# A change to a kernel

A Trainium2 kernel in raw Bass. Each change is traced through the code before it is run; then its result is given, and at the end why.

## The inputs

From the reference program:

~~~python
D_MODEL = 2048
BATCH = 1
SEQ = 256
DEPTH = 1
N_MIXERS = 3
EXPAND = 2
D_INNER = EXPAND * D_MODEL
CHUNK = 128
A_GROUPS = 8
A_GROUP_DIM = D_INNER // A_GROUPS
B_GROUPS = 8
B_GROUP_DIM = D_INNER // B_GROUPS
POOL_WINDOWS = (2, 4, 8, 16)
C_GROUPS = len(POOL_WINDOWS)
C_GROUP_DIM = D_INNER // C_GROUPS
EPS = 1e-6
FOX_HEADS = 8
FOX_HD = 128
FOX_WIDTH = FOX_HEADS * FOX_HD
Q_BLOCK = 128
MLSTM_HEADS = 4
MLSTM_DQK = 128
MLSTM_DV = 256
MLSTM_QK_WIDTH = MLSTM_HEADS * MLSTM_DQK
MLSTM_V_WIDTH = MLSTM_HEADS * MLSTM_DV
MLSTM_CHUNK = 64
D_FF = 5632
CONV_W = 3
OFF_FQ = 0
OFF_FK = OFF_FQ + FOX_WIDTH
OFF_FV = OFF_FK + FOX_WIDTH
OFF_FF = OFF_FV + FOX_WIDTH
OFF_MQ = OFF_FF + FOX_HEADS
OFF_MK = OFF_MQ + MLSTM_QK_WIDTH
OFF_MV = OFF_MK + MLSTM_QK_WIDTH
OFF_MO = OFF_MV + MLSTM_V_WIDTH
OFF_MI = OFF_MO + MLSTM_V_WIDTH
OFF_MF = OFF_MI + MLSTM_HEADS
OFF_GA = OFF_MF + MLSTM_HEADS
OFF_GM = OFF_GA + D_MODEL
D_IN = OFF_GM + D_MODEL
_drawn_inputs = setup_inputs
def setup_inputs(seed=0):
    out = dict(first_inputs(seed))
    for name, value in second_inputs(seed + 1).items():
        if name != "x":
            out[name + "_2"] = value
    return out
def setup_inputs(seed=0):
    import zlib
    import numpy as np
    out = dict(_drawn_inputs(seed))
    spreads = {}
    factors = {'a_v_gain': 4.802,
     'q_norm_g_2': 3.874,
     'k_norm_g_2': 3.06,
     'm_i_bias_2': 64.0,
     'conv_b_2': 4.084}
    for name, (base, spread) in spreads.items():
        noise = np.random.default_rng([zlib.crc32(name.encode()), seed]).standard_normal(out[name].shape)
        drawn = base * np.exp(spread * noise) if base else spread * noise
        out[name] = __import__('jax').numpy.asarray(drawn.astype(out[name].dtype))
    for name, factor in factors.items():
        out[name] = (out[name] * factor).astype(out[name].dtype)
    return out
~~~

## The kernel

This version passes the check below. Parts that the changes do not touch are left out, as marked.

~~~python
import concourse.bass as bass
from concourse import mybir
import numpy as np
from collections import namedtuple
P = 128
S = 256
D = 2048
E = 4096
FF = 5632
KD, KE, KF = D // P, E // P, FF // P
GROUPS = 8
HEADS = 8
# ... lines 13 to 15 left out
ROWS_PER_CHUNK = 2
CHUNK = ROWS_PER_CHUNK * COLS
CHUNK_ROWS = ROWS_PER_CHUNK * P
RING = 4
# ... lines 20 to 24 left out
FQ, FK, FV, FG, MQ, MK, MV, MO, MI, MF, GA, GM, END = (
# ... lines 26 to 40 left out
for _name, _counts in PHASES:
    FIRST_CHUNK[_name], FIRST_GROUP[_name] = _c, _g
    _c += sum(_counts)
# ... lines 44 to 47 left out
PARAMS = {}
_n = 0
for _name, _w in (("a_norm", KD), ("norm1", KD), ("norm2", KD), ("b_s", GROUPS),
                  ("conv0", 2 * KF), ("conv1", 2 * KF), ("conv2", 2 * KF), ("conv_b", 2 * KF),
                  ("q_norm", 1), ("k_norm", 1), ("m_norm", 2 * M_HEADS), ("gate_bias", 16)):
    PARAMS[_name] = (_n, _n + _w)
# ... lines 54 to 64 left out
FINAL_ROW_AT = (23, 27)
WIDE_STEPS = {
    "v": (((0, None), (1, None), (2, None), (3, None)),
          ((0, 3), (1, 2)),
          ((0, None), (1, 3), (2, None)),
          ((0, 2), (1, 3))),
# ... lines 71 to 83 stand in the diff
UG_ORDER = ((0, "C0"), (0, "C1"), (0, "C2"), (0, "C3"), (1, "C0"), 1, 5, (1, "C1"), (1, "C2"), (1, "C3"), 7, 6,
            (3, "C0"), (3, "C1"), 3, 2, 4, (3, "C2"), (3, "C3"))
UG_ITEMS = len(UG_ORDER)
UG_HALF_ENDS = (16, 18)
MID_TURN = 0
MID_PAIRED = ((1, "C0"), (1, "C1"), (1, "C2"), (1, "C3"), (2, "C0"), 1, 5, (2, "C1"), (2, "C2"), (2, "C3"), 7, 6,
              (3, "C0"), (3, "C1"), 2, 3, 4, (3, "C2"), (3, "C3"))
MID_SINGLE = ((1, "C0"), (1, "C1"), (2, "C0"), (2, "C1"), (3, "C0"), (3, "C1"), 1, (1, "C2"), 5, (1, "C3"),
              (2, "C2"), 7, (2, "C3"), 6, 2, 3, 4, (3, "C2"), (3, "C3"))
MID_EARLY = ((1, "C0"), (1, "C1"), (2, "C0"), 1, (2, "C1"), (3, "C0"), (3, "C1"), (1, "C2"), 5, (1, "C3"),
             (2, "C2"), 7, (2, "C3"), 6, 2, 3, 4, (3, "C2"), (3, "C3"))
MID_PLAIN = tuple((_t, f"C{2 * _h + _k}") for _h in range(2) for _t in range(4) for _k in range(2))
MID_ORDER = {"vv": (MID_PAIRED,) * 2,
# ... lines 97 to 99 left out
for _name, _orders in MID_ORDER.items():
    SLOTS[_name] = []
    for _g, _order in enumerate(_orders):
        _c = 16 * _g
        for _k in range(len(_order)):
            if _k in NO_SLOT[_order]:
                SLOTS[_name].append(None)
# ... lines 107 to 117 stand in the diff
    FIRST_ITEM[_name] = len(ITEMS)
    if _name == "ug":
        for _g in range(GROUPS):
            for _step in UG_ORDER if _g else UG_FIRST:
                if isinstance(_step, int):
                    ITEMS.append(Item("ug", _g, _step, UG_TURN, None, None))
                else:
                    _turn, _k = _step[0], int(_step[1][1])
                    ITEMS.append(Item("ug", _g, 0, _turn, _k // 2, 2 * _turn + _k % 2))
        continue
    if _name in MID_ORDER:
        for _g, _order in enumerate(MID_ORDER[_name]):
            for _step in _order:
                if isinstance(_step, int):
                    ITEMS.append(Item(_name, _g, _step, MID_TURN, None, None))
                else:
                    _turn, _k = _step[0], int(_step[1][1])
                    ITEMS.append(Item(_name, _g, 0, _turn, _k // 2, 2 * _turn + _k % 2))
        continue
    if _name not in WIDE_STEPS:
        ITEMS += [Item(_name, None, 0, None, None, _k) for _k in range(sum(_counts))]
# ... lines 139 to 145 stand in the diff
                else:
                    ITEMS.append(Item(_name, _g, _what, _by_products, None, None))
FIRST_ITEM["end"] = len(ITEMS)
ITEM_AT = {item: n for n, item in enumerate(ITEMS)}
def in_ring(item):
    return not item.product or item.phase in SPREAD and item.product in (3, 2)
CHUNK_ITEMS = [n for n, item in enumerate(ITEMS) if in_ring(item)]
CHUNK_COUNT = {n: c for c, n in enumerate(CHUNK_ITEMS)}
QUADS = [(item.phase, item.group, item.turn) for item in ITEMS if item.product == 1]
GROUPS_BY_PRODUCTS = list(dict.fromkeys(quad[:2] for quad in QUADS))
B11, B12, B22, B21 = range(4)
PRODUCT_OF = {1: B11, 5: B11, 7: B12, 6: B11, 3: B22, 4: B11, 2: B21}
NEXT_IN_PLACE = {7: B11, 3: B12, 4: B22, 2: B21}
UG_NEXT_IN_PLACE = {7: B12, 4: B11}
# ... lines 160 to 165 left out
GAIN_AT = {FIRST_ITEM["ug"] + (-24, -8, 29, 48, 67, 86, 105, 124)[i]: i for i in range(GROUPS)}
BLOCKS_AT = {FIRST_ITEM["vv"] - 5: ("vv", B11), FIRST_ITEM["vv"] - 4: ("vv", B12),
             FIRST_ITEM["side"] - 3: ("side", B12), FIRST_ITEM["side"] - 2: ("side", B11),
             FIRST_ITEM["side"] + 64: ("side", B11, 4), FIRST_ITEM["side"] + 65: ("side", B12, 4),
             FIRST_ITEM["ug"] - 6: ("ug", B11), FIRST_ITEM["ug"] - 5: ("ug", B12),
             FIRST_ITEM["v"] + 8: ("v", B11), FIRST_ITEM["v"] + 9: ("v", B12),
             FIRST_ITEM["v"] + 10: ("v", B22), FIRST_ITEM["v"] + 12: ("v", B21),
# ... lines 173 to 179 stand in the diff
             FIRST_ITEM["gm1"]: ("gm1", B22), FIRST_ITEM["gm1"] + 2: ("gm1", B21),
             FIRST_ITEM["out2"] - 2: ("out2", B11), FIRST_ITEM["out2"] - 1: ("out2", B12),
             FIRST_ITEM["out2"]: ("out2", B22), FIRST_ITEM["out2"] + 2: ("out2", B21)}
def items_of(phase):
    names = [name for name, _ in PHASES] + ["end"]
    return FIRST_ITEM[names[names.index(phase) + 1]] - FIRST_ITEM[phase]
# ... lines 186 to 189 left out
def last_by_products(phase, g):
    return [turn for name, group, turn in QUADS if (name, group) == (phase, g)][-1]
def quad_of(item):
    return QUADS.index((item.phase, item.group, item.turn))
def quads_ahead(phase):
    return sum(FIRST_ITEM[name] < FIRST_ITEM[phase] for name, _, _ in QUADS)
def next_in_place(item):
    if item.phase == "side" and item.group not in (0, 1):
        return None
    return (UG_NEXT_IN_PLACE if item.phase in SPREAD else NEXT_IN_PLACE).get(item.product)
def block_row(q, b):
    phase, g, turn = QUADS[q]
    return chunk_in_stream(phase, g, 1 if b in (B12, B22) else 0, 2 * turn + (1 if b in (B22, B21) else 0))
def loads_of_block(q, b):
    return sum(phase not in SPREAD or b in (B11, B12) for phase, _, _ in QUADS[:q + 1])
def spread_quads(q):
    return sum(phase in SPREAD for phase, _, _ in QUADS[:q + 1])
def mid_quads(phase, g):
    return sum(name in MID_ORDER and (FIRST_ITEM[name], group) < (FIRST_ITEM[phase], g) for name, group, _ in QUADS)
def item_at_slot(phase, c):
    return FIRST_ITEM[phase] + SLOTS[phase].index(c)
def own_banks(phase, g):
    if phase in ("ug", "vv"):
        return UG_OWN_BANK
    if phase == "side":
# ... lines 215 to 223 stand in the diff
def sums_ahead(phase):
    return sum(len(turns) for name, turns in SUM_TURNS.items() if FIRST_ITEM[name] < FIRST_ITEM[phase])
def own_ahead(phase, g=0):
    return sum((FIRST_ITEM[name], group) < (FIRST_ITEM[phase], g) for name, group in GROUPS_BY_PRODUCTS)
def banks_of(item):
# ... lines 229 to 232 left out
    return max(n for n, item in enumerate(ITEMS) if (item.phase, item.group) == (phase, g) and
               banks_of(item) & {2 * half, 2 * half + 1})
def stream_of(item):
    if item.product:
        return block_row(quad_of(item), PRODUCT_OF[item.product])
    if item.group is None:
# ... lines 239 to 242 left out
def group_of(phase, g):
    n = FIRST_GROUP[phase] + g
    if phase in WIDE:
        end = half_end(phase, g // 2, g % 2) + 1
    else:
        end = FIRST_ITEM[phase] + sum(COUNTS[phase][:g + 1])
    return n % 2, end, n // 2 + 1
FIRST_APART_HEADS = tuple(max(0, (SLOTS["side"][_n] - HEAD_AT) // 4)
                          for _n in (MID_SINGLE.index(1) + len(MID_PAIRED), MID_SINGLE.index(1) + len(MID_PAIRED + MID_SINGLE)))
# ... lines 252 to 257 left out
        self.engine, self.sem, self.done = engine, sem, 0
# ... lines 259 to 262 left out
def build(nc, x, x_tokens, stream, w_s, params, gain_rows, final_rows, gate_w, identity, consts, out):
    kib = 1024
# ... lines 265 to 341 left out
    vv = sb("vv", "y", 24 * kib, [P, 2, 2 * 1024])
# ... lines 343 to 347 left out
    for name, phase, groups, blocks, halves in (
            ("mv", "vv", (0, 1), (8, 12), (40, 44)), ("mq", "side", (0,), (8, 12), (40, 44)),
            ("mk", "side", (1, 2), (56, 60), (40, 44)), ("ma", "side", (4,), (8, 12), (56, 60))):
# ... lines 351 to 392 left out
    g_hi = sb("g_hi", "y", 64 * kib, [P, KD, S], F32R)
    g_lo = sb("g_lo", "y", 80 * kib, [P, KD, S], F32R)
    x2_junk = sb("x2_junk", "y", 40 * kib, [P, 2, COLS])
    f_hi = sb("f_hi", "y", 0, [P, KF, S], F32R)
    f_lo = sb("f_lo", "y", 44 * kib, [P, KF, S], F32R)
    cg = sb("cg", "y", 88 * kib, [P, 4, S])
# ... lines 399 to 406 stand in the diff
                     ("y", 88 * kib))
    by_phase = {"vv": mid_sums, "v": v_wide, "out1": out1_wide, "gm0": gm_wide, "gm1": gm_wide, "out2": out2_wide, "down": down_wide}
    u_sum = sb("u_sum", "mix", 4 * kib, [P, 4, S])
    def wide(phase, g):
        if phase in MID_ORDER:
            return mid_wide[phase, g]
        return gated[g] if phase == "ug" else by_phase[phase]
# ... lines 414 to 432 left out
    def param(name, k=0, n=1):
        a, _ = PARAMS[name]
# ... lines 435 to 438 left out
    X, SV = XS[:, 0:2, :], XS[:, 2:4, :]
# ... lines 440 to 444 left out
        def __init__(self):
            self.made = {}
        def __getitem__(self, name):
            if name not in self.made:
                self.made[name] = nc.alloc_semaphore(name)
            return self.made[name]
    sem = Sems()
    raw_full = [sem[f"raw_full{i}"] for i in range(RING)]
    block_full = [sem[f"block_full{b}"] for b in range(4)]
    hi_ready, lo_ready, mm_done = sem["hi_ready"], sem["lo_ready"], sem["mm_done"]
    group_read = [sem["group_read0"], sem["group_read1"]]
    def load_x(queue, n):
        at_b = slice(*X_PARTS[n])
        queue.dma_start(xf[:, at_b, :], x[:, at_b, :]).then_inc(sem[f"x_in{n}"], 16)
    def half_chunk(j):
        return slice(j * COLS, (j + 1) * COLS)
    def col_block(q):
# ... lines 462 to 465 left out
    with block:
        @block.sync
        def _(sp):
            sp.dma_start(raw[:, 0, half_chunk(0)], stream[0][:, half_chunk(0)]).then_inc(sem["first_half_in"], 16)
            sp.dma_start(raw[:, 0, half_chunk(1)], stream[0][:, half_chunk(1)]).then_inc(raw_full[0], 16)
            load_x(sp, 1)
            for c in (1, 2, 3):
                sp.dma_start(raw[:, c, :], stream[stream_of(ITEMS[c])]).then_inc(raw_full[c], 16)
                if c == 2:
                    load_x(sp, 2)
            def load_block(q, b):
# ... lines 477 to 491 stand in the diff
                if n in (0, 2):
                    load_x(sp, 3 + n // 2)
                if n == 4:
                    sp.dma_start(par[:, KD:N_PARAMS], params[:, KD:N_PARAMS]).then_inc(sem["params_in"], 16)
                if n in BLOCKS_AT:
                    phase, b, *of = BLOCKS_AT[n]
                    if phase == "side" and of == [4]:
                        sp.wait_ge(sem["scores_read"], HEADS)
                    if phase == "down":
                        sp.wait_ge(sem["f_lo_ready"], UP_TURNS)
                    if phase == "gm0":
                        sp.wait_ge(sem["am_lo_ready"], 4)
                    if phase == "out2" and b in (B22, B21):
                        sp.wait_ge(group_read[1], group_of("pa1", 1)[2])
                    if phase == "out1" and b in (B11, B12):
                        sp.wait_ge(sem["sv_ready"], GROUPS)
                    if phase == "out1" and b == B22:
# ... lines 509 to 515 stand in the diff
                        sp.wait_ge(sem["in_lo_ready"], 6)
                    if i >= 2:
                        sp.wait_ge(sem["sv_read"], i - 1)
                    sp.dma_start(gain_row[:, i % 2, :], gain_rows[i]).then_inc(sem[f"gain_in{i % 2}"], 16)
            sp.wait_ge(sem["out_ready"], 1)
            sp.dma_start(out[:, 0, col_block(3)], xw[:, 0, col_block(3)]).then_inc(sem["stored"], 16)
            sp.wait_ge(sem["out_ready"], 3)
            sp.dma_start(out[:, 1, last_half(1)], xw[:, 1, last_half(1)]).then_inc(sem["stored"], 16)
            sp.wait_ge(sem["stored"], 16 * 6)
        @block.tensor
        def _(pe):
# ... lines 527 to 542 left out
            def features(a_both, quads=None, before=0):
                def chunk(buf, slot, k, last):
                    if quads and k % 2 == 0:
                        pe.wait_ge(sem[quads], before + k // 2 + 1)
                    blocks = [(b, j) for b in range(4) for j in range(ROWS_PER_CHUNK)]
# ... lines 548 to 567 left out
                def two_chunks(g, k):
# ... lines 569 to 571 left out
                    blocks = [(b, j) for b in range(4) for j in range(ROWS_PER_CHUNK)]
# ... lines 573 to 585 left out
                    if not low_first:
                        for i in range(2):
                            pe.wait_ge(lo_ready, c + i + 1)
                            low_blocks(blocks, buf, (c + i) % RING, k + i, False).then_inc(mm_done, 1)
# ... lines 590 to 607 left out
            def opens(item, bank):
                key = (item.phase, item.group, bank)
                new = key not in opened
                if new:
                    opened.add(key)
                    _, _, read = group_of(item.phase, 2 * item.group + bank // 2)
# ... lines 614 to 618 left out
            def opens_mid(item):
                phase, g, p = item.phase, item.group, item.product
                ahead, copied, bank = own_ahead(phase, g), 2 * mid_quads(phase, g), own_banks(phase, g)
                if p == 1:
                    pe.wait_ge(sem["own_read"], ahead)
# ... lines 624 to 637 left out
                if before == 1:
                    pe.wait_ge(sem["p1_ready"], ahead + 1)
# ... lines 640 to 693 left out
            def wide_product(item, a_hi, a_lo, slot):
# ... lines 695 to 698 left out
                for j in range(2):
# ... lines 700 to 703 left out
                    else:
                        of = {5: 0, 6: 1, 7: 2, 3: 3}[p]
# ... lines 706 to 716 left out
            for n in range(items_of("v")):
# ... lines 718 to 724 left out
                elif item.product:
                    if item.product == 1:
                        pe.wait_ge(sem["sums_lo_ready"], sum_slot("v", item.turn) + 1)
# ... lines 728 to 731 left out
            def y_turned(i):
# ... lines 733 to 737 left out
                pe.wait_ge(sem["own_read"], own_ahead("ug", i + 1))
                blocks_turned(t2).then_inc(sem["y_turned"], 1)
            def spatial(i):
# ... lines 741 to 744 left out
                pe.wait_ge(sem["own_read"], own_ahead("ug", max(i, 1)))
# ... lines 746 to 760 left out
            def x_turned(n, of):
                pe.wait_ge(sem["xw_ready"], n + 1)
                if n in (0, 2):
                    pe.wait_ge(sem["own_read"], own_ahead("out1", n // 2 + 1))
                if n in (4, 6):
                    pe.wait_ge(sem["own_read"], own_ahead("out2", n // 2 - 1))
# ... lines 767 to 772 left out
                blocks_turned(of).then_inc(sem["x_turned"], 1)
            out1_second = product_item("out1", 1, 4, 1) - FIRST_ITEM["out1"] - 8
            for n in range(items_of("out1")):
# ... lines 776 to 778 left out
                if item.product:
                    if item.product == 1 and item.group == 0:
                        pe.wait_ge(sem["y_lo_ready"], GROUPS)
                        pe.wait_ge(sem["sv_read"], GROUPS)
                        pe.wait_ge(sem["sums_lo_ready"], sums_ahead("out1") + sum_slot("out1", item.turn) + 1)
# ... lines 784 to 797 left out
            for n in range(items_of("vv")):
# ... lines 799 to 804 left out
                if item.product == 5 and item.group == 0:
                    pe.wait_ge(sem["sums_lo_ready"], sums_ahead("vv") + 1)
# ... lines 807 to 838 left out
            def qk_turned(n):
# ... lines 840 to 848 left out
                blocks_turned(wide("side", n // 2).half[n % 2]).then_inc(sem["qk_turned"], 1)
            def scores(n):
# ... lines 851 to 862 left out
                for a, w, t in TILES:
                    to = X[:, n // HEADS, a:a + w]
# ... lines 865 to 867 left out
            def transposes(n):
# ... lines 869 to 873 left out
                if n in FIRST_APART_HEADS:
                    pe.wait_ge(sem["p1_ready"], own_ahead("side", 1 + FIRST_APART_HEADS.index(n)) + 1)
# ... lines 876 to 940 left out
            for p in range(2):
                gm, pa, pm = f"gm{p}", f"pa{p}", f"pm{p}"
                for n in range(items_of(gm)):
# ... lines 944 to 946 left out
                    if item.product:
                        if item.product == 1 and p == 0:
                            pe.wait_ge(sem["m_done"], M_HEADS)
                            pe.wait_ge(sem["sums_lo_ready"], sums_ahead("gm0") + sum_slot("gm0", item.turn) + 1)
# ... lines 951 to 967 left out
            for n in range(items_of("out2")):
# ... lines 969 to 971 left out
                if item.product:
                    if item.product == 1 and item.group == 0:
                        pe.wait_ge(sem["merged_lo_ready"], 4)
                        pe.wait_ge(sem["sums_lo_ready"], sums_ahead("out2") + 1)
# ... lines 976 to 1006 left out
            for n in range(items_of("down")):
                at_item = FIRST_ITEM["down"] + n
                item = ITEMS[at_item]
                pe.wait_ge(lo_ready, at_item + 1)
                if item.product:
                    if item.product == 1 and item.group == 0:
                        pe.wait_ge(group_read[1], group_of("up", 2 * UP_TURNS - 1)[2])
                    if item.product == 1:
                        pe.wait_ge(sem["sums_lo_ready"], sums_ahead("down") + sum_slot("down", item.turn) + 1)
# ... lines 1016 to 1022 left out
        def _(act):
            activation = nc.scalar.activation
            steps = Steps(act, sem["act_step"])
            def high_of_chunk(n):
                item = ITEMS[n]
                if not in_ring(item):
                    b, q = PRODUCT_OF[item.product], quad_of(item)
# ... lines 1030 to 1036 stand in the diff
                else:
                    c = CHUNK_COUNT[n]
                    of = raw[:, c % RING, :]
                    act.wait_ge(raw_full[c % RING], 16 * (c // RING + 1))
                if n >= RING:
                    act.wait_ge(mm_done, n - RING + 1)
                activation(w_hi[:, n % RING, :], of[:], ACT.Copy).then_inc(hi_ready, 1)
# ... lines 1044 to 1051 left out
            def by_token(to, product, func, by):
                for t in range(2):
                    ins = activation(to[:, t, :], product[:, t, :], func, scale=by[:, t:t + 1])
                return ins
            def gained_high(norm, q, of):
                for b in range(4):
                    k = 4 * q + b
                    ins = activation(norm.hi[:, k, :], of[:, b, :], ACT.Copy, scale=param(norm.gain, k))
                ins.then_inc(sem["g_hi_ready"], 1)
            def sums_of_squares(kind, q, of, junk, before):
                if before:
                    act.wait_ge(sem["sq_ready"], before)
                for t in range(2):
                    ins = activation(junk[:, t, :], of[:, t, col_block(q)], ACT.Square, accum_out=x_ss[:, kind, t, q:q + 1])
# ... lines 1066 to 1087 left out
            def sums_high(phase, n):
                if n - 2 in SUMS_AT[phase]:
                    i = SUMS_AT[phase].index(n - 2)
                    act.wait_ge(sem["sums_ready"], sums_ahead(phase) + i + 1)
                    activation(by_phase[phase].sums_hi[i][:], by_phase[phase].sums[:], ACT.Copy).then_inc(sem["sums_hi_ready"], 1)
            def first_product(phase, n):
                for name, g in GROUPS_BY_PRODUCTS:
# ... lines 1095 to 1097 left out
                    if n == product_item(phase, g, turn, 6):
                        act.wait_ge(mm_done, product_item(phase, g, turn, 1) + 1)
                        if phase == "ug":
                            if g:
                                act.wait_ge(sem["u_used"], g)
                        elif phase == "out1" and g == 0:
                            act.wait_ge(sem["u_used"], GROUPS)
                        elif phase == "out1":
                            act.wait_ge(sem["own_read"], own_ahead(phase, g))
                            act.wait_ge(sem["sq_ready"], 4)
                        elif phase == "gm0":
                            act.wait_ge(sem["m_done"], M_HEADS)
                        elif phase == "gm1":
                            act.wait_ge(sem["merged_turned"], 2)
                        elif phase == "out2" and g == 0:
                            act.wait_ge(mm_done, FIRST_ITEM["out2"])
                        elif phase == "out2":
                            act.wait_ge(sem["own_read"], own_ahead(phase, g))
                        elif phase == "v":
                            act.wait_ge(sem["x_sq_ready"], 2)
                            act.wait_ge(group_read[0], g)
                        elif g == 0:
# ... lines 1120 to 1126 stand in the diff
                product, read, _ = done("v", q)
                activation(v_all[:, q], product, ACT.Copy).then_inc(read, 1)
            def v_gelu(q):
                act.wait_ge(group_read[q % 2], q // 2 + 1)
                at_v = v_all[:, q]
                by_token(at_v, at_v, ACT.Gelu_apprx_tanh, scale).then_inc(sem["v_ready"], 1)
# ... lines 1133 to 1186 left out
            def u_gelu(i):
                _, end, read = group_of("ug", 2 * i)
                act.wait_ge(group_read[0], read)
                by_token(gated[i].act, gated[i].act, ACT.Gelu_apprx_tanh, scale).then_inc(sem["u_act_ready"], 1)
            def gate_t(i):
                _, end, read = group_of("ug", 2 * i + 1)
# ... lines 1193 to 1225 left out
            for n in range(items_of("out1")):
                split("out1", n)
                if n in RESIDUAL_AT:
                    t, half = divmod(RESIDUAL_AT.index(n), 2)
                    at_half = slice(half * D // 2, (half + 1) * D // 2)
                    if n == RESIDUAL_AT[0]:
                        act.wait_ge(lo_ready, FIRST_ITEM["out1"])
# ... lines 1233 to 1249 left out
            def mid_copies(at_item):
# ... lines 1251 to 1257 left out
                to = {1: wide(phase, g).p1, 5: wide(phase, g).p5, 7: wide(phase, g).p7}[p]
                activation(to, XS[:, own_banks(phase, g)[p], :], ACT.Copy).then_inc(sem["p1_ready" if p == 1 else "own_copied"], 1)
            def half_result(phase, n):
                buf, _, read = group_of(phase, n)
                act.wait_ge(group_read[buf], read)
                return wide(phase, n // 2).half[n % 2]
            def vv_out(n):
                if n == 0:
                    act.wait_ge(sem["scale_ready"], 2)
                by_token(vv[:, :, col_block(n)], half_result("vv", n), ACT.Copy, scale).then_inc(sem["vv_out"], 1)
            def gate_a_tanh(n):
                by_token(ga[:, GA_PLACE[n - 8]], half_result("side", n), ACT.Tanh, scale_half).then_inc(sem["ga_ready"], 1)
            for n in range(items_of("vv")):
# ... lines 1271 to 1273 left out
                if c == 0:
                    act.wait_ge(lo_ready, FIRST_ITEM["vv"])
# ... lines 1276 to 1295 left out
            for n in range(items_of("side")):
# ... lines 1297 to 1301 left out
                    activation(z_sq[:], half_result("side", k)[:], ACT.Square).then_inc(sem["z_sq_ready"], 1)
# ... lines 1303 to 1333 left out
                if c in (55, 63):
                    n = c // 8
                    product, read, _ = done("side", n)
                    by_token(mo[:, :, col_block(n - 6)], product, ACT.Tanh, scale_half).then_inc(read, 1)
                if c in (87, 95):
                    n = c // 8
                    product, read, _ = done("side", n)
# ... lines 1341 to 1397 left out
            def take_low(i, g):
                buf, end, _ = group_of("up", 2 * i + g)
# ... lines 1400 to 1434 left out
            for n in range(items_of("down")):
# ... lines 1436 to 1442 left out
                sums_high("down", n)
                first_product("down", FIRST_ITEM["down"] + n)
                for q in range(3):
                    if FIRST_ITEM["down"] + n == half_end("down", q // 2, q % 2) + 1 + (q < 2):
                        act.wait_ge(group_read[q % 2], group_of("down", q)[2])
# ... lines 1448 to 1451 left out
        def _(dve):
# ... lines 1453 to 1455 left out
            def low_of_chunk(n):
                item = ITEMS[n]
                if not in_ring(item):
                    of = wide(item.phase, item.group).blocks[buffer_of(quad_of(item), PRODUCT_OF[item.product])][:]
                else:
                    of = raw[:, CHUNK_COUNT[n] % RING, :]
                dve.wait_ge(hi_ready, n + 1)
                v.tensor_tensor(w_lo[:, n % RING, :], of, w_hi[:, n % RING, :].bitcast(F32),
                                ALU.subtract).then_inc(lo_ready, 1)
            def block_sum(item, to, a, b):
                to, a, b = (wide(item.phase, item.group).blocks[buffer_of(quad_of(item), k)] for k in (to, a, b))
                v.tensor_tensor(to[:], a[:], b[:], ALU.add).then_inc(sem["block_sums"], 1)
            def block_sums(n):
                item, before = ITEMS[n], ITEMS[n - 1]
                if item.product == 1:
                    q = quad_of(item)
                    dve.wait_ge(block_full[B11], 16 * loads_of_block(q, B11))
# ... lines 1473 to 1481 stand in the diff
                elif before.product == 1:
                    q = quad_of(before)
                    dve.wait_ge(block_full[B22], 16 * loads_of_block(q, B22))
                    dve.wait_ge(sem["block_sums"], sums_made(q, 5))
                    block_sum(before, B12, B22, B12)
                elif item.product == 5:
                    dve.wait_ge(lo_ready, n + 1)
                    block_sum(item, B11, B22, B11)
                elif item.product == 6:
                    dve.wait_ge(block_full[B21], 16 * loads_of_block(quad_of(item), B21))
                    dve.wait_ge(lo_ready, n + 1)
                    block_sum(item, B11, B21, B11)
# ... lines 1494 to 1502 left out
            def low(to, of, hi, count, value, after):
                dve.wait_ge(sem[count], value)
                return v.tensor_tensor(to, of, hi.bitcast(F32), ALU.subtract).then_inc(sem[after], 1)
            def gained_low(norm, q, before, of):
                dve.wait_ge(sem["g_hi_ready"], before + q + 1)
                for b in range(4):
                    k = 4 * q + b
                    ins = v.scalar_tensor_tensor(norm.lo[:, k, :], of[:, b, :], param(norm.gain, k),
# ... lines 1511 to 1522 left out
            def first_chunk_low(j, hi, after):
                dve.wait_ge(hi, 1)
                at_j = half_chunk(j)
                v.tensor_tensor(w_lo[:, 0, at_j], raw[:, 0, at_j], w_hi[:, 0, at_j].bitcast(F32),
                                ALU.subtract).then_inc(after, 1)
# ... lines 1528 to 1553 left out
            def own_products(phase, n):
                p1, u_a, u_b = by_phase[phase].p1, by_phase[phase].u_a, by_phase[phase].u_b
                for name, g in GROUPS_BY_PRODUCTS:
                    if name != phase:
                        continue
                    after = n - product_item(phase, g, last_by_products(phase, g), 6)
# ... lines 1560 to 1573 left out
            def v_result(q):
                half = q % 2
                dve.wait_ge(mm_done, half_end("v", q // 2, half) + 1)
                to = v_all[:, q]
# ... lines 1578 to 1626 left out
            def ug_own_products(i, k):
                at_6 = product_item("ug", i, UG_TURN, 6)
                after = FIRST_ITEM["ug"] + UG_ITEMS * i + k - at_6
                g = gated[i]
                p5, p6, p7 = (XS[:, UG_OWN_BANK[p], :] for p in (5, 6, 7))
                if after == 0:
                    dve.wait_ge(sem["p1_ready"], own_ahead("ug", i) + 1)
# ... lines 1634 to 1641 left out
            def u_result(i):
                buf, end, read = group_of("ug", 2 * i)
                dve.wait_ge(mm_done, end)
                dve.wait_ge(sem["own_read"], own_ahead("ug", i + 1))
# ... lines 1646 to 1688 left out
            def added(phase, q, of):
                product, read, value = done(phase, q)
                v.tensor_tensor(of[:, :, col_block(q)], product[:], of[:, :, col_block(q)], ALU.add).then_inc(read, 1)
# ... lines 1692 to 1700 left out
            def add_products(phase, n, to):
                p1, u_a, u_b = by_phase[phase].p1, by_phase[phase].u_a, by_phase[phase].u_b
                for g in range(2):
                    n0, n1 = col_block(2 * g), col_block(2 * g + 1)
                    at_6 = product_item(phase, g, last_by_products(phase, g), 6)
                    after = n - at_6
# ... lines 1707 to 1722 left out
            for n in range(items_of("out1")):
# ... lines 1724 to 1731 left out
                if n == 0:
                    gate_times(GROUPS - 1)
                    y_product(GROUPS - 1)
                    dve.wait_ge(mm_done, FIRST_ITEM["out1"])
# ... lines 1736 to 1746 left out
            def mid_own_products(phase, n):
                for name, g in GROUPS_BY_PRODUCTS:
                    if name != phase:
                        continue
                    of, at_6 = wide(phase, g), product_item(phase, g, MID_TURN, 6)
                    after = n - at_6
# ... lines 1753 to 1759 left out
                    if after == 2:
                        link(v.tensor_tensor(of.u_a, of.p5, of.u_a, ALU.add))
                        v.tensor_tensor(of.p5, of.p5, of.p7, ALU.add).then_inc(sem["own_read"], 1)
            def mid_results(phase, n):
                for name, g in GROUPS_BY_PRODUCTS:
                    for h in range(2):
                        if name == phase and n == half_end(phase, g, h):
                            buf, end, _ = group_of(phase, 2 * g + h)
# ... lines 1768 to 1796 left out
            def row(n):
                to, rows = head_row[n % 2], rows_split[:].bitcast(F32)
                v.tensor_scalar(to[:, 0:P], rows[:, 0:P], head_pick[:, n:n + 1], None, ALU.mult)
                v.tensor_scalar(to[:, P:P + S], rows, head_pick[:, n:n + 1], None, ALU.mult).then_inc(sem["head_row_ready"], 1)
# ... lines 1801 to 1837 left out
            for n in range(items_of("side")):
# ... lines 1839 to 1907 left out
                if step == 0 and 0 <= m < M_HEADS:
                    dve.wait_ge(sem["hm_sq_ready"], m + 1)
                    buf, _, read = group_of("side", 6 + m // 2)
# ... lines 1911 to 2016 left out
            def conv_taps(i, g, to):
# ... lines 2018 to 2025 left out
                after = sem[("cg_ready", "cv_ready")[g]]
                ins.then_inc(after, 1)
                dve.wait_ge(after, i + 1)
# ... lines 2029 to 2070 left out
            for n in range(items_of("down")):
# ... lines 2072 to 2077 left out
                split("down", n)
                up_end(UP_TURNS - 1, n)
                if n == SUMS_AT["down"][0]:
                    dve.wait_ge(mm_done, FIRST_ITEM["down"])
                sums_low("down", n)
                sums_of_rows("down", n, f_hi, f_lo)
                add_products("down", at_item, xw)
# ... lines 2085 to 2092 left out
        def _(pool):
            p = nc.gpsimd
            def rstd(to, of, count, value, after):
                pool.wait_ge(sem[count], value)
                p.tensor_tensor(to, of, minus_half[:, 0:of.shape[1]], ALU.pow).then_inc(sem[after], 1)
            def add_block(n):
                item = ITEMS[n]
                if item.phase not in SPREAD or item.product not in ((1, 5, 6) if item.phase == "ug" else (1, 5)):
                    return
                q = quad_of(item)
                product, to, b = {1: (7, B12, B22), 5: (6, B11, B22), 6: (4, B11, B21)}[item.product]
                if item.product == 1:
# ... lines 2105 to 2111 stand in the diff
                add_block(n)
                if n == FIRST_ITEM["v"] + 18:
                    rstd(n_rstd[:, 0:2], n_ms[:, 0:2], "ms_ready", 1, "rstd_ready")
                if n == FIRST_ITEM["ug"] + 6:
                    rstd(v_stat[:, 4:6], v_stat[:, 2:4], "v_ms_ready", 1, "v_rstd_ready")
                if n == FIRST_ITEM["vv"] + 13:
# ... lines 2118 to 2131 left out
def lay_out(i):
# ... lines 2133 to 2135 left out
    vv = [chunks_of(w2[:, a:b]) for a, b in ((FV, FG), (MV, MO))]
# ... lines 2137 to 2149 left out
    stream = np.concatenate([a.reshape(-1, P, CHUNK) for a in parts])
# ... lines 2151 to 2191 left out
~~~

## The check

Each version is built for the chip and then run in the instruction-level simulator with its race detector on. The run must end, and the outputs must be finite and agree with the reference within bounds. A version can fail by a data race, a semaphore race, a deadlock, NaN or inf, wrong values, a read of memory that it has not written, or a refusal by the build. The simulator fills memory that was never written with NaN and refuses most reads of bytes that still belong to an earlier tile.

## Change 1, to the kernel above

~~~diff
--- before.py
+++ after.py
@@ -71,13 +71,13 @@
     "out1": (((0, None), (1, None), (6, None), (2, 4), (3, 5), (7, None)),
              ((0, None), (1, None), (2, 4), (3, 5), (6, None), (7, None))),
     "down": (((3, None), (4, None), (8, None), (9, None), (5, 0), (6, 1), (7, 2), (10, None)),
-             ((3, 0), (7, None), (4, 1), (5, 2), (8, 6), (9, None), (10, None))),
+             ((3, 0), (4, 1), (5, 2), (7, 6), (8, 10), (9, None))),
     "gm0": (((0, 3), (1, 2)),),
     "gm1": (((0, None), (1, 3), (2, None)),),
     "out2": (((0, None), (2, 1), (3, None)),) * 2,
 }
-SUM_TURNS = {"v": (3, 2), "out1": (4, 5), "vv": (0,), "down": (0, 1, 2, 6), "gm0": (3, 2), "out2": (1,)}
-SUMS_AT = {"v": (4, 8), "out1": (2, 6), "vv": (-7,), "down": (3, 7, 11, 64), "gm0": (-8, -5), "out2": (-7,)}
+SUM_TURNS = {"v": (3, 2), "out1": (4, 5), "vv": (0,), "down": (0, 1, 2, 6, 10), "gm0": (3, 2), "out2": (1,)}
+SUMS_AT = {"v": (4, 8), "out1": (2, 6), "vv": (-7,), "down": (3, 7, 11, 64, 76), "gm0": (-8, -5), "out2": (-7,)}
 UG_TURN = 2
 UG_FIRST = ((0, "C0"), (0, "C1"), 1, (0, "C2"), 5, (0, "C3"), (1, "C0"), 7, 6, (1, "C1"), (1, "C2"), (1, "C3"),
             3, 2, 4, (3, "C0"), (3, "C1"), (3, "C2"), (3, "C3"))
@@ -107,11 +107,13 @@
             else:
                 SLOTS[_name].append(_c)
                 _c += 1
-SPREAD = ("ug", "vv", "side")
+SPREAD = ("ug", "vv", "side", "down")
+TWO_SUMS = ("vv", "side", "down")
 WIDE = tuple(WIDE_STEPS) + SPREAD
 PLAIN = ("C0", "C1", "C2", "C3")
 MIXED = (1, "C0", 5, 7, "C1", 6, 3, "C2", 4, 2, "C3")
 MIXED_LATE = ("C0", 1, "C1", 5, 7, "C2", 6, 3, "C3", 4, 2)
+MIXED_SPREAD = (1, "C0", 5, "C1", 7, "C2", 6, 3, 2, "C3", 4)
 Item = namedtuple("Item", "phase group product turn half row")
 ITEMS, FIRST_ITEM = [], {}
 for _name, _counts in PHASES:
@@ -139,7 +141,8 @@
         continue
     for _g, _steps in enumerate(WIDE_STEPS[_name]):
         for _turn, _by_products in _steps:
-            for _what in (PLAIN if _by_products is None else MIXED_LATE if _name in ("gm1", "out2") else MIXED):
+            _mixed = MIXED_LATE if _name in ("gm1", "out2") else MIXED_SPREAD if _name in SPREAD else MIXED
+            for _what in PLAIN if _by_products is None else _mixed:
                 if _what in PLAIN:
                     _k = int(_what[1])
                     ITEMS.append(Item(_name, _g, 0, _turn, _k // 2, 2 * _turn + _k % 2))
@@ -173,7 +176,7 @@
              FIRST_ITEM["out1"] + 5: ("out1", B11), FIRST_ITEM["out1"] + 6: ("out1", B12),
              FIRST_ITEM["out1"] + 8: ("out1", B22), FIRST_ITEM["out1"] + 10: ("out1", B21),
              FIRST_ITEM["down"] + 10: ("down", B11), FIRST_ITEM["down"] + 11: ("down", B12),
-             FIRST_ITEM["down"] + 13: ("down", B22), FIRST_ITEM["down"] + 14: ("down", B21),
+             FIRST_ITEM["down"] + 13: ("down", B11, 1), FIRST_ITEM["down"] + 14: ("down", B12, 1),
              FIRST_ITEM["gm0"] - 4: ("gm0", B11), FIRST_ITEM["gm0"] - 3: ("gm0", B12),
              FIRST_ITEM["gm0"] - 2: ("gm0", B22), FIRST_ITEM["gm0"] - 1: ("gm0", B21),
              FIRST_ITEM["gm1"] - 2: ("gm1", B11), FIRST_ITEM["gm1"] - 1: ("gm1", B12),
@@ -215,9 +218,11 @@
         return {0: TWO_BANKS, 1: FIRST_APART, 2: FIRST_APART}.get(g, ONE_BANK)
     return OWN_BANK
 def sums_made(q, p):
-    ahead = sum(1 if phase == "ug" else 2 if phase in MID_ORDER else 4 for phase, _, _ in QUADS[:q])
-    return ahead + ({5: 1, 4: 2} if QUADS[q][0] in MID_ORDER else {5: 1, 7: 2, 6: 3, 4: 4})[p]
+    ahead = sum(1 if phase == "ug" else 2 if phase in TWO_SUMS else 4 for phase, _, _ in QUADS[:q])
+    return ahead + ({5: 1, 4: 2} if QUADS[q][0] in TWO_SUMS else {5: 1, 7: 2, 6: 3, 4: 4})[p]
 def buffer_of(q, b):
+    if QUADS[q][0] == "down":
+        return b + 2 * ((q - quads_ahead("down")) % 2)
     return b if b == B21 or QUADS[q][0] in SPREAD else (b + q - quads_ahead(QUADS[q][0])) % 3
 def sum_slot(phase, turn):
     return SUM_TURNS[{"gm1": "gm0", "ug": "v", "side": "vv"}.get(phase, phase)].index(turn)
@@ -399,8 +404,8 @@
     cv = sb("cv", "y", 92 * kib, [P, 4, S])
     silu_t = sb("silu_t", "mix", 0, [P, 4, S])
     down_wide = Wide(sb, "d", [("mix", 0), ("mix", 4 * kib), ("y", 88 * kib), ("y", 92 * kib)],
-                     [("h", 0), ("h", 4 * kib), ("h", 8 * kib), ("y", 12 * kib)],
-                     [("h", 12 * kib), ("h", 16 * kib), ("h", 20 * kib), ("y", 56 * kib)], ("h", 24 * kib), ("h", 28 * kib),
+                     [("h", 0), ("h", 4 * kib), ("h", 8 * kib), ("y", 12 * kib), ("y", 16 * kib)],
+                     [("h", 12 * kib), ("h", 16 * kib), ("h", 20 * kib), ("y", 56 * kib), ("y", 60 * kib)], ("h", 24 * kib), ("h", 28 * kib),
                      ("h", 24 * kib))
     out1_wide = Wide(sb, "o", [("mix", 0), ("mix", 4 * kib), ("x", 12 * kib), ("x", 4 * kib)],
                      [("h", 8 * kib), ("h", 12 * kib)], [("h", 24 * kib), ("h", 28 * kib)], ("h", 0), ("h", 16 * kib),
@@ -477,15 +482,16 @@
                 phase, g, _ = QUADS[q]
                 sp.dma_start(wide(phase, g).blocks[buffer_of(q, b)][:], stream[block_row(q, b)]).then_inc(block_full[b], 16)
             for n, item in enumerate(ITEMS):
-                if next_in_place(item) is not None and quad_of(item) + 1 < len(QUADS):
-                    q = quad_of(item)
-                    if QUADS[q + 1][0] == item.phase:
+                after = 2 if item.phase == "down" else 1
+                if next_in_place(item) is not None and quad_of(item) + after < len(QUADS):
+                    q = quad_of(item) + after
+                    if QUADS[q][0] == item.phase:
                         sp.wait_ge(lo_ready, n + 1)
-                        load_block(q + 1, next_in_place(item))
+                        load_block(q, next_in_place(item))
                 if in_ring(item) and CHUNK_COUNT[n] + RING < len(CHUNK_ITEMS):
                     c = CHUNK_COUNT[n] + RING
                     sp.wait_ge(lo_ready, n + 1)
-                    if item.phase in MID_ORDER and item.product == 2:
+                    if item.phase in TWO_SUMS and item.product == 2:
                         sp.wait_ge(sem["block_sums"], sums_made(quad_of(item), 4))
                     sp.dma_start(raw[:, c % RING, :], stream[stream_of(ITEMS[CHUNK_ITEMS[c]])]).then_inc(
                         raw_full[c % RING], 16)
@@ -509,7 +515,10 @@
                         sp.wait_ge(sem["sv_read"], GROUPS)
                     if phase == "out1" and b == B21:
                         sp.wait_ge(sem["y_ready"], GROUPS)
-                    load_block(QUADS.index((phase, of[0], MID_TURN)) if of else quads_ahead(phase), b)
+                    if of and phase == "down":
+                        load_block(quads_ahead(phase) + of[0], b)
+                    else:
+                        load_block(QUADS.index((phase, of[0], MID_TURN)) if of else quads_ahead(phase), b)
                 if n in GAIN_AT:
                     i = GAIN_AT[n]
                     if i == 0:
@@ -1030,7 +1039,7 @@
                     of = wide(item.phase, item.group).blocks[buffer_of(q, b)]
                     if item.product in (1, 3, 2):
                         act.wait_ge(block_full[b], 16 * loads_of_block(q, b))
-                    elif item.phase in SPREAD and item.product != 5 and not (item.phase in MID_ORDER and item.product == 4):
+                    elif item.phase in SPREAD and item.product != 5 and not (item.phase in TWO_SUMS and item.product == 4):
                         act.wait_ge(sem[f"block_added{item.product}"], 16 * spread_quads(q))
                     else:
                         act.wait_ge(sem["block_sums"], sums_made(q, item.product))
@@ -1120,7 +1129,7 @@
                             act.wait_ge(sem["sums_lo_ready"], sums_ahead(phase) + 3)
                         else:
                             act.wait_ge(sem["own_read"], own_ahead(phase, g))
-                            act.wait_ge(sem["sums_lo_ready"], sums_ahead(phase) + 4)
+                            act.wait_ge(sem["sums_lo_ready"], sums_ahead(phase) + 5)
                         own = own_banks(phase, g)
                         activation(wide(phase, g).p1[:], XS[:, own[1], :], ACT.Copy).then_inc(sem["p1_ready"], 1)
             def v_taken(q):
@@ -1473,9 +1482,9 @@
                     dve.wait_ge(block_full[B12], 16 * loads_of_block(q, B12))
                     dve.wait_ge(lo_ready, n + 1)
                     block_sum(item, B11, B12, B11)
-                elif item.phase in MID_ORDER and item.product == 2:
+                elif item.phase in TWO_SUMS and item.product == 2:
                     dve.wait_ge(lo_ready, n + 1)
-                    to = wide(item.phase, item.group).blocks[B11]
+                    to = wide(item.phase, item.group).blocks[buffer_of(quad_of(item), B11)]
                     v.tensor_tensor(to[:], to[:], raw[:, CHUNK_COUNT[n] % RING, :], ALU.add).then_inc(sem["block_sums"], 1)
                 elif item.phase in SPREAD:
                     return
@@ -2105,7 +2114,7 @@
                     pool.wait_ge(sem["block_sums"], sums_made(q, 5))
                 else:
                     pool.wait_ge(lo_ready, n + 1)
-                p.dma_start(wide(item.phase, item.group).blocks[to][:], stream[block_row(q, b)], accum_op=ALU.add).then_inc(
+                p.dma_start(wide(item.phase, item.group).blocks[buffer_of(q, to)][:], stream[block_row(q, b)], accum_op=ALU.add).then_inc(
                     sem[f"block_added{product}"], 16)
             pool.wait_ge(sem["minus_half_ready"], 1)
             for n in range(1, FIRST_ITEM["end"]):
~~~

### Trace

1. Hunks in order.
   - `WIDE_STEPS["down"]`: group 1 becomes (3,0),(4,1),(5,2),(7,6),(8,10),(9).
   - `SUM_TURNS`/`SUMS_AT`: fifth sum, turn 10, at item 76.
   - `SPREAD` gains "down"; `TWO_SUMS` and `MIXED_SPREAD` are new, and the item order changes.
   - `BLOCKS_AT`: B11 and B12 of quad 1 are loaded at down+13 and +14 instead of B22 and B21.
   - `sums_made`: two per down quad. `buffer_of`: two buffer pairs by parity.
   - `down_wide`: sums parts at y 16 KiB and y 60 KiB.
   - Sync: in-place loads run two quads ahead; the ring release waits for `block_sums`; the load index changes.
   - Scalar: the waits for products 4, 6, 7, and +5 on `sums_lo_ready`.
   - Vector: product 2 adds the ring slot. Pool: the target goes through `buffer_of`.

2. Item numbers. Group 0 has five plain turns and three mixed: 5·4 + 3·11 = 53 items. The turns run (3) 0-3, (4) 4-7, (8) 8-11, (9) 12-15, (5,0) 16-26, (6,1) 27-37, (7,2) 38-48, (10) 49-52. Group 1 runs (3,0) 53-63, (4,1) 64-74, (5,2) 75-85, (7,6) 86-96, (8,10) 97-107, (9) 108-111. Each mixed turn keeps seven products and four chunks.

3. Does the fifth sum overwrite live features? `f_hi` at y 0 holds 44 rows of 1 KiB (S × 4 bytes), so y 16-20 KiB is k 16..19, turn 4. `f_lo` at y 44 KiB puts k 16 at y 60 KiB. Turn 4 is last used in group 1 by C3, item 64+9 = 73. The sum is taken at 76, and its high copy is traced at 78 by `if n - 2 in SUMS_AT[phase]`. Product 1 of turn 10 is item 97 and waits through `sum_slot("down", 10)` = slot 4. The placement comes after the last reader in trace order. The split sum's wait for that reader is not traced here. The fourth sum at y 12 KiB follows turn 3, which ends by item 63.

4. Does `p1` clash with the sums' shared `rows` buffer at h 24 KiB? Group 1's copy is at product 6 of turn 10, item 97+6 = 103, behind `sums_ahead(phase) + 5`. All five lows are then done, so the copy is held. Group 0's product 6 of turn 2 is item 44 and waits +3, while the next sum comes only at 64.

5. One quad's block arithmetic, quad 0 (items 16..26 = 1, C0, 5, C1, 7, C2, 6, 3, 2, C3, 4).
   - Item 16: Vector waits `lo_ready`, then B11 becomes B11+B12, sum 1. Product 5 waits `sums_made(q,5)`.
   - Pool at item 16 waits for that same sum before accumulating B22 into B12, so Vector's read of B12 is finished. Product 7 waits `block_added7`.
   - Pool at item 18 waits `lo_ready, n + 1`, then adds B22 to B11. Product 6 at 22 waits `block_added6`.
   - Item 24: Vector waits its low half, then adds raw B21 to B11, sum 2. B11 was last read by product 6, whose low half is earlier. Product 4 then sees B11+B12+B22+B21, the same combination that the `MID_ORDER` phases form.
   - Sync refills the ring slot of item 24 only after `sums_made(q, 4)`.
   
   Both accumulate counts, 16·`spread_quads(q)`, match one DMA per spread quad each. `block_added4` belongs to "ug" alone, and its quads come first.

6. Buffers. Quad 0 holds buffers 0 and 1, quad 1 holds 2 and 3, and quad 2 holds 0 and 1 again. Quad 2's B12 is loaded at quad 0's product 7 (item 20) after `lo_ready`, its B11 at product 4 (item 26). Both readers are finished with those bytes. Quad 7 gets its load from quad 5, and quads 6 and 7 load nothing further, since `quad_of(item) + after < len(QUADS)` fails if down closes the list. Data overwrites close here. Buffers 2 and 3 are at y 88 and 92 KiB, over `cg` and `cv`; the first loads are behind `f_lo_ready` at `UP_TURNS`.

7. Do the load counters still identify a load? All loads of one block kind use one semaphore: `.then_inc(block_full[b], 16)`. Let L be the loads of B11 before down. Quad 0's B11 goes out at item 10, bringing the total to 16(L+1), and quad 1's at item 13, bringing it to 16(L+2). Scalar at item 16 waits `block_full[b], 16 * loads_of_block(q, b)` = 16(L+1), as Vector does. Between the two issues Sync waits on `lo_ready` for items 11..13. Those are plain chunks of turns 8 and 9, which come from `raw`, not from the block buffer. Nothing there shows that quad 0's DMA has finished, so both are in flight on one semaphore.

8. Could queue order on Sync rescue this? The Trainium skill's DMA page ("Why a DMA increments its semaphore by 16 and not by 1") says that each DMA's engines finish independently, and that with two in flight on one semaphore, early increments of the later can fill the earlier's count. It also denies FIFO completion per issuing engine. So such a count can be reached by, for example, 12 increments of quad 0 and 4 of quad 1, with part of quad 0's block not landed.

9. Is that only the prologue? Middle trip: quad 1's B12, issued at item 14, is first waited for at quad 1's product 1, item 27. Quad 2's B12 is issued at item 20 behind `lo_ready` of item 20, which depends on quad 0's loads only. So quad 2's increments are not ordered after quad 1's. For B11, quad 2 is issued at item 26, before item 27's wait. Last trip: quad 7's B12 goes out at quad 5's product 7, before quad 6's product 1 has waited for quad 6's load. In item order, each load two ahead comes before the wait for the previous one, in every trip where such a load exists. With a distance of one, as in the other phases, the next load of a kind followed `lo_ready` of a product made from the previous load, so the earlier DMA was complete. The ring keeps `raw_full[c % RING]` per slot, and `gain_in{i % 2}` is per buffer; `block_full` has no such split for the new pair.

10. Other places. No wait cycle appears: quad 1's blocks need nothing from quad 0, and the product-2 sum needs only its own item's low half, which Scalar and Vector produce earlier. Pool's DMA accumulate is issued from gpsimd, as the page requires. The order after product 6 changes from 3, C2, 4, 2, C3 to 3, 2, C3, 4. The rest of `add_products` and of `wide_product` is left out, so their waits are not judged.

11. Weighing. The block arithmetic, buffer reuse and the fifth sum hold on the printed lines. The unordered increments of `block_full[B11]` and `block_full[B12]` exist on every schedule from the first down quad, while a wrong value would need a particular arrival. A detector should report the semaphore first, as a wait that increments of two DMAs can meet.

Verdict before the run: it fails with a semaphore race (chance of passing: 11 in 100).

### Result

The version failed with a semaphore race.

~~~text
SemaphoreRace: DVE (I-19897) waits for semaphore $105 block_full1 >= 464, which can be met by SP (I-1604) (incremented it to 464) and also by SP (I-1614) (incremented it to 480): on hardware the wait may pass after either.
~~~

## Trying a fix

Step 7 found this: DVE's wait `block_full1 >= 464` is the B12 count `16 * loads_of_block(q, B12)`; SP's I-1604 makes 464, and I-1614, the load for the other buffer pair, makes 480. Each down buffer needs its own semaphore; B22's and B21's are free there.

~~~diff
--- before.py
+++ after.py
@@ -204,6 +204,9 @@
     phase, g, turn = QUADS[q]
     return chunk_in_stream(phase, g, 1 if b in (B12, B22) else 0, 2 * turn + (1 if b in (B22, B21) else 0))
+def full_of(q, b):
+    return buffer_of(q, b) if QUADS[q][0] == "down" else b
 def loads_of_block(q, b):
-    return sum(phase not in SPREAD or b in (B11, B12) for phase, _, _ in QUADS[:q + 1])
+    return sum(full_of(k, of) == full_of(q, b) for k in range(q + 1)
+               for of in ((B11, B12) if QUADS[k][0] in SPREAD else range(4)))
 def spread_quads(q):
     return sum(phase in SPREAD for phase, _, _ in QUADS[:q + 1])
@@ -481,5 +484,6 @@
             def load_block(q, b):
                 phase, g, _ = QUADS[q]
-                sp.dma_start(wide(phase, g).blocks[buffer_of(q, b)][:], stream[block_row(q, b)]).then_inc(block_full[b], 16)
+                sp.dma_start(wide(phase, g).blocks[buffer_of(q, b)][:], stream[block_row(q, b)]).then_inc(
+                    block_full[full_of(q, b)], 16)
             for n, item in enumerate(ITEMS):
                 after = 2 if item.phase == "down" else 1
@@ -1039,5 +1043,5 @@
                     of = wide(item.phase, item.group).blocks[buffer_of(q, b)]
                     if item.product in (1, 3, 2):
-                        act.wait_ge(block_full[b], 16 * loads_of_block(q, b))
+                        act.wait_ge(block_full[full_of(q, b)], 16 * loads_of_block(q, b))
                     elif item.phase in SPREAD and item.product != 5 and not (item.phase in TWO_SUMS and item.product == 4):
                         act.wait_ge(sem[f"block_added{item.product}"], 16 * spread_quads(q))
@@ -1479,6 +1483,6 @@
                 if item.product == 1:
                     q = quad_of(item)
-                    dve.wait_ge(block_full[B11], 16 * loads_of_block(q, B11))
-                    dve.wait_ge(block_full[B12], 16 * loads_of_block(q, B12))
+                    dve.wait_ge(block_full[full_of(q, B11)], 16 * loads_of_block(q, B11))
+                    dve.wait_ge(block_full[full_of(q, B12)], 16 * loads_of_block(q, B12))
                     dve.wait_ge(lo_ready, n + 1)
                     block_sum(item, B11, B12, B11)
~~~

Even and odd down quads now count on different semaphores. The next load on either is issued only after `lo_ready` of a product that follows the counted waits. `loads_of_block` keeps its values before down, and odd quads continue the B22 and B21 counts left by out2. The risk is a miscount there, or a second fault in left-out lines, such as the sums' placement or the new product order; the printed lines make a pass more likely. Chance of passing: 77 in 100.

The patched version passed the check.

The run confirms that one semaphore per kind and buffer pair closes the race, with the two-quad lookahead and both pairs kept. The patch cures the fault and gives up nothing of the change; the printed lines show no other place to mend. The shared `full_of` mapping was tested only as a whole, and not on a chip. The odd quads continue counts left by earlier phases, which held.

## Why change 1 failed

A wait for a count is safe from an uncounted increment if that increment is ordered after the wait or after all the increments it counts; here it was ordered after neither. The Trainium skill's DMA page gives the chip's side: two DMAs in flight on one semaphore can fill each other's count, with stale reads measured on trn2, so such a kernel can read stale bytes there. Before the change, `quad_of(item) + 1` put each in-place load behind `lo_ready` of a product that comes after the waits for the last load of its kind.

The trace in hindsight. The forecast was right. Step 7 decided it; step 8 holds for B12. Step 9's reason for the other phases is worded too widely: under `NEXT_IN_PLACE` the next B11 follows product 7, made from B12 and B22, and the next B12 follows product 3, which reads B22. The earlier load was complete there because product 1 and its sum, which come before those products, had already waited for its count. Recounted: items 53 and 112 in all, product 6 at 44 and 103, in-place loads at 20 and 26, first loads at 10, 11, 13 and 14. The message names B12, while step 7 worked through B11. The patched version settles the doubts of steps 3 and 10 under the check, including the wait for the fifth sum and the left-out waits in `add_products`; it settles nothing about the chip. Step 3's wait for the last reader of turn 4 was not traced there, as that step says.

To carry over. When a change loads buffers further ahead or adds a second set of them, check for each DMA semaphore whose waits ask for less than the total of the loads in flight that the previous load's full count was waited for before the next load is issued; otherwise order the next load after that count, or give each buffer set its own semaphore and make the same check within each set.
